# A change to a kernel

A Trainium2 kernel in raw Bass. Each change is traced through the code before it is run; then its result is given, and at the end why.

## The inputs

From the reference program:

~~~python
D_MODEL = 1024
BATCH = 1
SEQ = 256
DEPTH = 2
CTX_LEN = 256
GRID_W = 64
EPS = 1e-6
ROPE_THETA = 10000.0
Q_BLOCK = 128
M_HEADS = 4
M_DH = 96
M_WIDTH = M_HEADS * M_DH
M_CHUNK = 64
M_CONV = 3
A_HEADS = 6
A_KV = 2
A_DH = 64
A_WIDTH = A_HEADS * A_DH
L_HEADS = 4
L_NOPE = 64
L_ROPE = 32
L_QK = L_NOPE + L_ROPE
L_DV = 64
L_QRANK = 256
L_KVRANK = 128
L_WIDTH = L_HEADS * L_DV
MIX_WIDTH = M_WIDTH + A_WIDTH + L_WIDTH
IN_SIZES = (M_WIDTH, M_WIDTH, M_WIDTH, M_WIDTH, 4 * M_HEADS,
            A_WIDTH, A_KV * A_DH, A_KV * A_DH,
            L_QRANK, L_KVRANK, L_ROPE)
IN_WIDTH = sum(IN_SIZES)
D_FF = 3584
N_EXPERTS = 8
TOP_K = 2
F32 = jnp.float32
kernel_name = 'hybrid_mlstm_gqa_mla_prefix_dit'
_drawn_inputs = setup_inputs
def setup_inputs(seed: int = 0) -> dict:
    key = jax.random.key(seed)
    ks = iter(jax.random.split(key, 32))
    def nrm(shape, scale):
        return jax.random.normal(next(ks), shape, F32) * scale
    def gain(shape):
        return 1.0 + nrm(shape, 0.1)
    nd = (DEPTH + 1) // 2
    nm = DEPTH // 2
    d = D_MODEL
    gate_offset = jnp.tile(jnp.repeat(jnp.array([0.0, 3.0], F32), M_HEADS), 2)
    return {
        'x': nrm((BATCH, SEQ, d), 1.0),
        'c': nrm((BATCH, d), 1.0),
        'ctx': nrm((BATCH, CTX_LEN, d), 1.0),
        'c_ctx': nrm((d,), 1.0),
        'mod_w': nrm((DEPTH, d, 6 * d), 0.5 * d ** -0.5),
        'mod_b': nrm((DEPTH, 6 * d), 0.01),
        'norm_mix': gain((DEPTH, d)),
        'norm_ffn': gain((DEPTH, d)),
        'w_in': nrm((DEPTH, d, IN_WIDTH), d ** -0.5),
        'm_conv': nrm((DEPTH, M_CONV, 2 * M_WIDTH), M_CONV ** -0.5),
        'm_gate_b': gate_offset + nrm((DEPTH, 4 * M_HEADS), 0.5),
        'm_norm': gain((DEPTH, M_WIDTH)),
        'a_qnorm': gain((DEPTH, A_DH)),
        'a_knorm': gain((DEPTH, A_DH)),
        'l_cq_norm': gain((DEPTH, L_QRANK)),
        'l_ckv_norm': gain((DEPTH, L_KVRANK)),
        'l_wuq': nrm((DEPTH, L_QRANK, L_HEADS * L_QK), L_QRANK ** -0.5),
        'l_wukv': nrm((DEPTH, L_KVRANK, L_HEADS * (L_NOPE + L_DV)), L_KVRANK ** -0.5),
        'l_qnorm': gain((DEPTH, L_QK)),
        'l_knorm': gain((DEPTH, L_QK)),
        'w_out': nrm((DEPTH, MIX_WIDTH, d), MIX_WIDTH ** -0.5),
        'ffn_wg': nrm((nd, d, D_FF), d ** -0.5),
        'ffn_wu': nrm((nd, d, D_FF), d ** -0.5),
        'ffn_wd': nrm((nd, D_FF, d), D_FF ** -0.5),
        'moe_router': nrm((nm, d, N_EXPERTS), d ** -0.5),
        'moe_wg': nrm((nm, N_EXPERTS, d, D_FF), d ** -0.5),
        'moe_wu': nrm((nm, N_EXPERTS, d, D_FF), d ** -0.5),
        'moe_wd': nrm((nm, N_EXPERTS, D_FF, d), D_FF ** -0.5),
    }
def setup_inputs(seed=0):
    import zlib
    import numpy as np
    out = dict(_drawn_inputs(seed))
    spreads = {}
    factors = {'mod_b': 3.657,
     'm_norm': 2.774,
     'a_qnorm': 8.0,
     'a_knorm': 8.0,
     'l_cq_norm': 8.0,
     'l_ckv_norm': 6.788,
     'l_qnorm': 8.0,
     'l_knorm': 8.0}
    for name, (base, spread) in spreads.items():
        noise = np.random.default_rng([zlib.crc32(name.encode()), seed]).standard_normal(out[name].shape)
        drawn = base * np.exp(spread * noise) if base else spread * noise
        out[name] = jnp.asarray(drawn.astype(out[name].dtype))
    for name, factor in factors.items():
        out[name] = (out[name] * factor).astype(out[name].dtype)
    return out
~~~

## The kernel

This version passes the check below. Parts that the changes do not touch are left out, as marked.

~~~python
from contextlib import ExitStack
import numpy as np
import concourse.bass as bass
from concourse import mybir
F32 = mybir.dt.float32
F32R = mybir.dt.float32r
I32 = mybir.dt.int32
U32 = mybir.dt.uint32
ALU = mybir.AluOpType
ACT = mybir.ActivationFunctionType
AX = mybir.AxisListType
P = 128
NT = 4
TOK = NT * P
D = 1024
KT = D // P
EPS = 1e-6
DEPTH = 2
MH, MD = 4, 96
MW = MH * MD
AH, AKV, AD = 6, 2, 64
LH, NOPE, ROPE = 4, 64, 32
LQK = NOPE + ROPE
QRANK, KVRANK = 256, 128
FF = 3584
NE = 8
FS = 512
# ... lines 28 to 30 left out
SLOT = 4 * 512
PAIRS = 3
C_ID, C_SEL, C_MF, C_MB = 0, 128, 640, 1024
C_COSA, C_SINA, C_COSL, C_SINL = 1408, 1536, 1664, 1728
# ... lines 35 to 41 stand in the diff
    for h in range(4):
        c[h, C_SEL + h * P:C_SEL + (h + 1) * P] = 1
    t, s = np.arange(P)[:, None], np.arange(P)[None, :]
    c[:, C_MF + 128:C_MF + 256] = np.where(s <= t, 0, NEG)
# ... lines 46 to 49 left out
    rows, cols = (tok // 64).astype(np.float32), (tok % 64).astype(np.float32)
    for dim, cc, cs in ((AD, C_COSA, C_SINA), (ROPE, C_COSL, C_SINL)):
        nf = dim // 4
        inv = (np.float32(10000.0) ** (-np.arange(nf, dtype=np.float32) / np.float32(nf))).astype(np.float32)
        ar, ac = rows[:, None] * inv, cols[:, None] * inv
# ... lines 55 to 67 left out
        self.at = {}
    def add(self, name, bank):
        self.at[name] = (bank, self.count[bank])
        self.count[bank] += 1
# ... lines 72 to 74 left out
    att = [("A", h, t) for t in query_tiles(layer) for h in range(AH + LH)]
# ... lines 76 to 85 left out
def plan_banks():
    plan = BankPlan()
    for i in range(12):
        plan.add(("mod", 0, i), i % 2)
        if i:
            plan.add(("modT", 0, i - 1), 2 + (i - 1) % 2)
    plan.add(("modT", 0, 11), 3)
    pieces = modulation_pieces()
    for L in range(DEPTH):
        for k in range(KT):
            plan.add(("norm", L, "a", k), k % 4)
        for h in range(8):
            plan.add(("conv", L, h), (h + 4) % 8)
# ... lines 99 to 116 stand in the diff
                plan.add((part, L, unit), b)
            if L == 0 and unit in pieces:
                i = pieces[unit]
                if i < 12:
                    plan.add(("mod", 1, i), 3)
                if i:
                    plan.add(("modT", 1, i - 1), 4)
        gs = (0, 1) if L == 0 else (1,)
        for k in range(KT):
            plan.add(("outT", L, k), k % 4)
        for g in gs:
            for half in range(2):
                plan.add(("gateA", L, g, half), 4 + half)
# ... lines 130 to 172 left out
def build(nc, a, consts, out):
    plan = plan_banks()
# ... lines 175 to 178 left out
    with ExitStack() as ctx:
# ... lines 180 to 182 left out
        def sem(name):
            if name not in sems:
                sems[name] = ctx.enter_context(nc.semaphore(name))
            return sems[name]
# ... lines 187 to 191 left out
        def over(name, under, at, shape):
            return nc.alloc_sbuf_tensor_at(name, shape, F32R, offset=places[under] + 4 * at)
        ring = placed_sb("ring", [P, RING * SLOT])
        spare = placed_sb("spare", [P, SLOT])
        mix = placed_sb("mix", [P, 7 * SLOT])
        X = sb("X", [P, NT, D])
# ... lines 198 to 201 left out
        gains = sb("gains", [P, DEPTH, G_END])
        scr = placed_sb("scr", [P, 2048])
# ... lines 204 to 210 left out
        def view(t, at, *dims):
            n = int(np.prod(dims))
            v = t[:, at:at + n]
            if len(dims) == 1:
                return v
            if len(dims) == 2:
                return v.rearrange("p (a b) -> p a b", a=dims[0])
            return v.rearrange("p (a b c) -> p a b c", a=dims[0], b=dims[1])
        PMO = view(mix, 0, NT, 400)
        PG = view(mix, 1600, NT, 512)
        PAVCQ = view(mix, 3648, NT, 384)
        PCKV = view(mix, 5184, NT, 160)
        PMV = view(mix, 5824, NT, 384)
        QK = view(mix, 7360, 8, TOK)
        GT = view(mix, 11456, 4, TOK)
# ... lines 226 to 232 left out
        CT = view(hT, 1024, 3, TOK)
        PA = view(hT, 1024, 2, 512)
# ... lines 235 to 237 left out
        WT = view(hT, 3584, 512)
        PTM = view(mix, 1600, 512)
        XN = view(bigA, 0, NT, D)
        OROW = XN
        QR = view(bigA, 0, NT, LH, LQK)
        KR = view(bigA, 1536, NT, LH, LQK)
        rows_f = view(bigA, 3072, 2, 512)
        rows_b = view(hT, 2560, 2, 512)
        MT = view(bigB, 0, 8, TOK)
# ... lines 247 to 253 stand in the diff
        GM = view(bigA, 0, 2, P)
        SM = view(bigA, 256, 2, P)
        SMT = view(bigA, 512, 2, P)
        GBC_F = view(hT, 0, 2, D)
        SQ = view(scr, 0, NT, 512)
        SIL = view(scr, 0, 2, 512)
        H = view(scr, 1024, 512)
        SILF = view(scr, 0, NT, 512)
        MODROW = view(scr, 0, 2, 512)
        MODB = view(scr, 1024, 2, 512)
# ... lines 264 to 270 stand in the diff
        XTH, XTL = TH[:, 2:4, :].rearrange("p a (b c) -> p (a b) c", c=P), TL[:, 2:4, :].rearrange("p a (b c) -> p (a b) c", c=P)
        at_small = [0]
        def tiny(n):
# ... lines 274 to 277 left out
        cqG = tiny(6).rearrange("p (l k) -> p l k", l=2)
        ss, rs = tiny(8), tiny(4)
        gss = tiny(48)
        grs = tiny(48)
        nmax, rsum, rinv = tiny(1), tiny(4), tiny(1)
        den = tiny(2)
        dabs = tiny(2)
        stab = tiny(64).rearrange("p (k t h) -> p k t h", k=4, t=4)
        LG = tiny(16).rearrange("p (t e) -> p t e", t=2)
        RT = tiny(64).rearrange("p (k e) -> p k e", k=8)
        MX, IDXF = tiny(8), tiny(4)
# ... lines 289 to 292 left out
        OH = view(scr, 0, 2, 8)
        bank = [ctx.enter_context(nc.psum_tensor(f"bank{b}", [P, 512], F32)) for b in range(8)]
# ... lines 295 to 299 left out
        def take_out(eng, name):
            b, n = plan.at[name]
            eng.wait_ge(bank_full[b], n + 1)
            return bank[b], bank_free[b]
        def evacuated(eng, name):
            b, n = plan.at[name]
            eng.wait_ge(bank_free[b], n + 1)
# ... lines 307 to 321 left out
        def load(src, nk, n, last, pair=None):
# ... lines 323 to 337 left out
        for L in range(DEPTH):
# ... lines 339 to 384 left out
        def moe_src(e, tile):
# ... lines 386 to 388 left out
            if m == "d":
                src = w[bass.ds(e * FF + FS * j, FS), 512 * c:512 * (c + 1)]
            else:
                src = w[bass.ds(e * D + 512 * c, 512), FS * j:FS * (j + 1)]
# ... lines 393 to 405 left out
        def round_tile(act, hi, raw):
            act.activation(hi, raw, ACT.Copy).then_inc(split_hi, 1)
# ... lines 408 to 456 left out
        def modulated(eng, to, o, L, w, k, g0):
            shift, scale = (0, 1) if w == "a" else (3, 4)
            for g in range(g0, 2):
                cols = slice(256 * g, 256 * (g + 1))
                sc, sh = modT[:, L, scale, k, g:g + 1], modT[:, L, shift, k, g:g + 1]
                if eng is nc.scalar:
                    ins = eng.activation(to[:, cols], o[:, cols], ACT.Identity, scale=sc, bias=sh)
                else:
                    ins = eng.tensor_scalar(to[:, cols], o[:, cols], sc, sh, ALU.mult, ALU.add)
# ... lines 466 to 469 left out
        def _(sp):
            def fill(n):
                slot, src, nk, w = loads[n]
                if n >= RING:
                    is_free(sp, freed[n - RING])
                sp.dma_start(slot_ap(slot, nk, w), src).then_inc(slot_full[slot], 16)
# ... lines 476 to 478 left out
            with sp.Fori(1, NJ) as j:
                for i in range(6):
                    slot = (ffn_from + i) % RING
                    sp.wait_ge(split_lo, (j - 1) * 6 + (starts["ffn"] + i + 1))
                    if i < 4:
                        src = (wg, wu)[i // 2][512 * (i % 2):512 * (i % 2 + 1), bass.ds(j * FS, FS)]
                    else:
                        src = wd[bass.ds(j * FS, FS), 512 * (i % 2):512 * (i % 2 + 1)]
                    sp.dma_start(slot_ap(slot, 4, 512), src.rearrange("(k p) n -> p k n", p=P)).then_inc(slot_full[slot], 16)
# ... lines 488 to 507 left out
            over = overflow(sp)
            with sp.If(over > 0):
                experts(1)
            for t in range(2):
                sp.wait_ge(sem("out_row_ready"), t + 1)
                sp.dma_start(out[0, t * P:(t + 1) * P, :], X[:, 2 + t, :]).then_inc(sem("stored"), 16)
            sp.wait_ge(sem("stored"), 32)
        @block.gpsimd
        def _(pool):
            with nc.allow_non_contiguous_dma("small parameters"):
# ... lines 518 to 524 left out
                for L in range(DEPTH):
                    pool.dma_start(cqG[:, L, 0:2], a["l_cq_norm"][L].rearrange("(k p) -> p k", p=P)).then_inc(sem("params_loaded"), 16)
                    pool.dma_start(cqG[:, L, 2:3], a["l_ckv_norm"][L].rearrange("(k p) -> p k", p=P)).then_inc(sem("params_loaded"), 16)
                    for at, name, n in ((G_M, "m_norm", MW), (G_AQ, "a_qnorm", AD), (G_AK, "a_knorm", AD),
                                        (G_LQ, "l_qnorm", LQK), (G_LK, "l_knorm", LQK), (G_GB, "m_gate_b", 16)):
                        pool.dma_start(gains[:, L, at:at + n], a[name][L].partition_broadcast(P)).then_inc(sem("params_loaded"), 16)
# ... lines 531 to 546 left out
        def _(pe):
# ... lines 548 to 567 left out
            def product(name):
                b, n = plan.at[name]
                if n:
                    pe.wait_ge(bank_free[b], n)
                return bank[b], bank_full[b]
# ... lines 573 to 600 left out
            def project(L):
# ... lines 602 to 615 left out
                for s, (_, n) in enumerate(ROWS_OF_W):
                    rows_product([("proj", L, s, t) for t in range(NT)], range(NT), n)
            def rows_product(names, ts, n):
                banks = [product(name) for name in names]
                for half in range(2):
                    w = split_tile()
                    for t, (o, full) in zip(ts, banks):
                        for k in range(4):
                            mm = three(o[:, 0:n], features(4 * half + k, slice(t * P, (t + 1) * P)),
                                       (w[0][:, k, :], w[1][:, k, :]), half + k == 0, half + k == 4)
                        if half:
                            mm.then_inc(full, 1)
# ... lines 628 to 633 stand in the diff
                    for t in range(NT):
                        mm = pe.transpose(o[0:4, t * P:(t + 1) * P], src[:, t, :], ident)
                    mm.then_inc(full, 1)
                pe.wait_ge(sem(f"gqa_ready{L}"), 1)
                for g in range(4):
                    o, full = product(("gqaT", L, g))
# ... lines 640 to 661 stand in the diff
                    for k in range(2):
                        mm = pe.matmul(o[:, 0:LH * LQK], CT[:, k, t * P:(t + 1) * P], wq[:, k, :], start=k == 0, stop=k == 1)
# ... lines 664 to 669 stand in the diff
                    for t in range(NT):
                        mm = pe.transpose(o[0:LQK, t * P:(t + 1) * P], (QR if g < 4 else KR)[:, t, g % 4, :], ident)
                    mm.then_inc(full, 1)
            def heads(L):
                for g in range(4):
                    evacuated(pe, ("gqaT", L, g))
                for g in range(8):
                    evacuated(pe, ("mlaH", L, g))
                pe.wait_ge(sem(f"qk_ready{L}"), 2)
                def scores(u):
                    kind, h, t = u
                    nk = 256 if t < 2 else TOK
                    rows = slice(t * P, (t + 1) * P)
                    if kind == "A":
# ... lines 684 to 692 left out
                    for i, (part, mask) in enumerate((("CF", C_MF), ("CB", C_MB))):
# ... lines 694 to 697 left out
                        pe.matmul(o[:, nk - 256:nk], ident, cst[:, m0:m0 + 256], start=False, stop=True).then_inc(full, 1)
                    o, full = product(("S", L, u))
                    pe.matmul(o[:, 0:nk], QK[0:MD, h, rows], QK[0:MD, 4 + h, 0:nk], start=True, stop=True).then_inc(full, 1)
                def turn(u, n):
                    kind, h, t = u
                    src = PA[:, n % 2, :] if kind == "A" else WT
# ... lines 704 to 816 left out
            def experts(p):
# ... lines 818 to 829 left out
                def expert(e):
                    at = [0]
# ... lines 832 to 918 left out
            over = overflow(pe)
# ... lines 920 to 922 left out
        def _(act):
            step = sem("act_step")
            steps = [0]
            def then(ins):
                steps[0] += 1
                ins.then_inc(step, 1)
                act.wait_ge(step, steps[0])
            def sqrt_of(L, name, v):
                act.wait_ge(sem(f"{name}_mean{L}"), 1)
                act.activation(v, v, ACT.Sqrt).then_inc(sem(f"{name}_root{L}"), 1)
            def norm(L, w):
# ... lines 934 to 938 left out
                for t in range(2 * g0, NT):
                    act.activation(bigB[:, t * D:(t + 1) * D], X[:, t, :], ACT.Square, accum_out=ss[:, t:t + 1]).then_inc(sem(f"squares_{L}{w}"), 1)
# ... lines 941 to 948 left out
                if (L, w) == (1, "f"):
                    for k in range(0, KT, 2):
                        o, free = take_out(act, ("norm", L, w, k))
                        modulated(act, HT[:, k, :], o, L, w, k, g0).then_inc(free, 1)
                    return
                for k in range(KT):
                    if k > 1:
                        act.wait_ge(sem(f"features_{L}{w}"), k - 1)
                    o, free = take_out(act, ("norm", L, w, k))
                    modulated(act, TMPK[:, k % 2, :], o, L, w, k, g0).then_inc(free, 1)
# ... lines 959 to 961 left out
            act.dma_start(cvec[:, :, 0], a["c_ctx"].rearrange("(k p) -> p k", p=P), allow_slow_non_contiguous=True).then_inc(sem("cvec_loaded"), 16)
            act.dma_start(X[:, 0:2, :], a["ctx"][0].rearrange("(t p) d -> p t d", p=P)).then_inc(sem("x_loaded"), 16)
            act.dma_start(X[:, 2:4, :], a["x"][0].rearrange("(t p) d -> p t d", p=P)).then_inc(sem("x_loaded"), 16)
# ... lines 965 to 970 stand in the diff
                        o, _ = take_out(act, ("conv", L, h))
                        act.activation(QK[0:MD, h, :], o[0:MD, :], ACT.Identity, scale=convw[:, L, h, 1:2]).then_inc(sem(f"middle_tap{L}"), 1)
                    static_split("ScalarE", starts["in", L] + 2 * c + 3)
                for s, w in enumerate(ROWS_OF_W):
                    more = s + 1 < len(ROWS_OF_W)
                    if more:
                        static_split("ScalarE", starts["in", L] + 2 * s + 6)
                    for t in (0, 2):
                        o, free = take_out(act, ("proj", L, s, t))
                        if w == W_GQA:
                            to, src = paired(t, o)
                            act.activation(to, src, ACT.Copy)
                            act.activation(PG[:, t, 384:512], o[:, 384:512], ACT.Copy).then_inc(free, 1)
                        else:
# ... lines 985 to 1020 stand in the diff
                act.activation(SQ[:, :, 0:384].rearrange("p t (h d) -> p t h d", h=LH), QR[:, :, :, :], ACT.Square).then_inc(sem(f"mla_squares{L}"), 1)
                act.wait_ge(sem(f"mla_squares_read{L}"), 1)
                act.activation(SQ[:, :, 0:256].rearrange("p t (h d) -> p t h d", h=LH), KR[:, :, :, 0:64], ACT.Square).then_inc(sem(f"mla_squares{L}"), 1)
                sqrt_of(L, "mla", grs[:, 0:48])
                for g in range(0, 8, 2):
                    o, free = take_out(act, ("mlaH", L, g))
                    act.activation(MT[0:LQK, g, :], o[0:LQK, :], ACT.Copy).then_inc(free, 1)
            def heads(L):
                count = {"A": 0, "M": 0}
                before = {"A": None, "M": None}
                def turned(u):
# ... lines 1032 to 1034 left out
                    act.activation((PT if kind == "A" else PTM)[:, 0:nk], o[:, 0:nk], ACT.Copy).then_inc(free, 1)
                for u in mixer_units(L):
# ... lines 1037 to 1047 left out
                    else:
                        if n:
                            act.wait_ge(sem(f"weights_ready{L}"), n)
                        for i, (part, e) in enumerate((("CF", EF), ("CB", EB))):
                            o, free = take_out(act, (part, L, u))
                            act.activation(e[:, 0:nk], o[:, 0:nk], ACT.Exp, bias=stab[:, i, t, h:h + 1]).then_inc(free, 1)
# ... lines 1054 to 1058 left out
            def out_project(L):
# ... lines 1060 to 1063 left out
                act.activation(SQ[:, t0:NT, 0:MW], OROW[:, t0:NT, 0:MW], ACT.Square).then_inc(sem(f"mlstm_squares{L}"), 1)
# ... lines 1065 to 1069 left out
                for k in range(KT):
                    o, _ = take_out(act, ("outT", L, k))
                    act.activation(HH[:, k, t0 * P:], o[:, t0 * P:], ACT.Copy).then_inc(sem(f"mix_rounded{L}"), 1)
# ... lines 1073 to 1076 left out
            def spread(L, kind, to):
                for g in groups(L):
                    for half in range(2):
                        o, free = take_out(act, (kind, L, g, half))
                        act.activation(to[:, g, 512 * half:512 * (half + 1)], o[:, :], ACT.Copy).then_inc(free, 1)
            def ffn():
                def step(j, more):
                    for i in range(6):
# ... lines 1085 to 1089 left out
                        if i == 3:
                            for f in range(4):
                                b, n = ffn_at("U", j, f)
                                act.wait_ge(bank_free[b], n + 1)
                                act.activation(TH[:, f, :], SILF[:, f, :], ACT.Copy).then_inc(sem("hidden_rounded"), 1)
# ... lines 1095 to 1101 left out
            def experts(p):
                def gathered(half, b, n):
                    act.wait_ge(bank_full[b], n + 1)
                    for k in range(4):
                        f = 4 * half + k
                        ins = act.activation(XTF[:, f, :], bank[b][:, k * P:(k + 1) * P], ACT.Identity,
                                             scale=modT[:, 1, 4, f, 1:2], bias=modT[:, 1, 3, f, 1:2])
                    ins.then_inc(bank_free[b], 1)
                def expert(e, more):
                    def turned(j):
                        b, n = moe_at(p, e, "HT", j)
                        act.wait_ge(bank_full[b], n + 1)
                        act.activation(TH[:, 0, :], bank[b][:, :], ACT.Copy).then_inc(sem("expert_rounded"), 1)
                    for i, (m, j, c) in enumerate(tiles):
# ... lines 1116 to 1131 left out
                        if (m, j) == ("d", NJ - 1):
                            b, n = moe_at(p, e, "Y", c)
                            act.wait_ge(bank_full[b], n + 1)
                            act.activation(YROW[:, 512 * c:512 * (c + 1)], bank[b][:, :], ACT.Copy).then_inc(bank_free[b], 1)
# ... lines 1136 to 1163 left out
            over = overflow(act)
# ... lines 1165 to 1168 left out
        def _(dve):
            step = sem("dve_step")
            steps = [0]
            def then(ins):
                steps[0] += 1
                ins.then_inc(step, 1)
                dve.wait_ge(step, steps[0])
            def mean(L, name, dst, src, n):
                then(dve.tensor_scalar(dst, src, 1.0 / n, EPS, ALU.mult, ALU.add)) if name is None else \
                    dve.tensor_scalar(dst, src, 1.0 / n, EPS, ALU.mult, ALU.add).then_inc(sem(f"{name}_mean{L}"), 1)
            def rstd(L, name, v):
                dve.wait_ge(sem(f"{name}_root{L}"), 1)
                then(dve.reciprocal(v, v))
            dve.wait_ge(sem("consts_loaded"), 16)
            then(dve.memset(rt[:, :, :, :], 0.0))
            def modulation(L, i):
# ... lines 1185 to 1191 left out
                if i:
                    s, half = (i - 1) // 2, (i - 1) % 2
                    o, free = take_out(dve, ("modT", L, i - 1))
                    src = o[:, 0:8].rearrange("p (k g) -> p k g", g=2)
                    dst = modT[:, L, s, 4 * half:4 * half + 4, :]
                    if s in (1, 4):
                        g = normG[:, L, s // 4, 4 * half:4 * half + 4].unsqueeze(2).broadcast_to([P, 4, 2])
                        ins = dve.scalar_tensor_tensor(out=dst, in0=src, scalar=1.0, in1=g, op0=ALU.add, op1=ALU.mult)
                    else:
                        ins = dve.tensor_copy(dst, src)
                    ins.then_inc(free, 1)
            def norm(L, w):
# ... lines 1204 to 1207 left out
                for t in range(2 * g0, NT):
                    dve.tensor_scalar(XN[:, t, :], X[:, t, :], rs[:, t:t + 1], None, ALU.mult).then_inc(sem(f"normed_{L}{w}"), 1)
# ... lines 1210 to 1212 left out
                elif L == 0:
                    for i in range(PAIRS):
                        static_split(rest, first + i)
                if (L, w) == (1, "f"):
                    for k in range(1, KT, 2):
                        o, free = take_out(dve, ("norm", L, w, k))
                        modulated(dve, HT[:, k, :], o, L, w, k, g0).then_inc(free, 1)
                    return
                for k in range(KT):
                    evacuated(dve, ("norm", L, w, k))
                    then(dve.tensor_copy(HH[:, k, :], TMPK[:, k % 2, :]))
                    dve.tensor_tensor(HL[:, k, :], TMPK[:, k % 2, :], HH[:, k, :].bitcast(F32), ALU.subtract)\
                        .then_inc(sem(f"features_{L}{w}"), 1)
# ... lines 1226 to 1231 stand in the diff
                    for h in range(4 * c, 4 * c + 4):
                        dve.wait_ge(sem(f"middle_tap{L}"), h + 1)
                        o, free = take_out(dve, ("conv", L, h))
                        src, dst = o[0:MD, :].rearrange(two, s=2), QK[0:MD, h, :].rearrange(two, s=2)
                        then(dve.scalar_tensor_tensor(out=dst[:, :, 1:256], in0=src[:, :, 0:255], scalar=convw[:, L, h, 0:1],
                                                      in1=dst[:, :, 1:256], op0=ALU.mult, op1=ALU.add))
                        dve.scalar_tensor_tensor(out=dst[:, :, 0:255], in0=src[:, :, 1:256], scalar=convw[:, L, h, 2:3],
                                                 in1=dst[:, :, 0:255], op0=ALU.mult, op1=ALU.add).then_inc(free, 1)
                    static_split(rest, starts["in", L] + 2 * c + 3)
                for s, w in enumerate(ROWS_OF_W):
                    more = s + 1 < len(ROWS_OF_W)
                    if more:
                        static_split(rest, starts["in", L] + 2 * s + 6)
                    for t in (1, 3):
                        o, free = take_out(dve, ("proj", L, s, t))
                        if w == W_GQA:
                            dve.tensor_copy(*paired(t, o))
                            dve.tensor_copy(PG[:, t, 384:512], o[:, 384:512]).then_inc(free, 1)
                        else:
# ... lines 1251 to 1256 stand in the diff
                    for q in range(2):
                        sin = cst[:, sin_at + i * dim:sin_at + (i + 1) * dim].rearrange("p (a b c) -> p a b c", a=2, b=2)[:, :, q, :]
                        xo = x.rearrange("p h (a b c) -> p h a b c", a=2, b=2)[:, :, :, 1 - q, :]
                        to = tm.rearrange("p h (a b c) -> p h a b c", a=2, b=2)[:, :, :, q, :]
                        for half in range(2):
                            ins = dve.tensor_tensor(to[:, :, half, :], xo[:, :, half, :],
                                                    sin[:, half, :].unsqueeze(1).broadcast_to([P, heads_n, dim // 4]), ALU.mult)
                    then(ins)
# ... lines 1265 to 1273 stand in the diff
                g = gtmp[:, :, :].rearrange("p t (d h) -> p t d h", d=2)
                for d in range(2):
                    ins = dve.scalar_tensor_tensor(out=g[:, :, d, :], in0=f[:, :, d, :], scalar=-1.0, in1=f[:, :, d, :],
                                                   op0=ALU.mult, op1=ALU.min)
                ins.then_inc(sem(f"gate_negated{L}"), 1)
                dve.wait_ge(sem(f"gate_log{L}"), 1)
                lf = LF[:, :, :].rearrange("p t (d h) -> p t d h", d=2)
                for d in range(2):
# ... lines 1282 to 1296 stand in the diff
                        ins = dve.tensor_tensor(heads_v[:, t, h0:h1, :], heads_v[:, t, h0:h1, :],
                                                gains[:, L, at:at + AD].unsqueeze(1).broadcast_to([P, h1 - h0, AD]), ALU.mult)
                then(ins)
                rope(lambda t: PG[:, t, :].rearrange("p (h d) -> p h d", d=AD), AD, C_COSA, C_SINA, 8,
# ... lines 1301 to 1308 stand in the diff
                    parts = ((0, 512),) if d == 0 else ((0, 256), (256, 512))
                    def seg(x, lo, hi):
                        return x[:, lo:hi] if d == 0 else x[:, lo:hi][:, ::-1]
                    for n, (lo, hi) in enumerate(parts):
                        init = 0.0 if n == 0 else rows[0:4, 0, 0:1]
                        then(dve.tensor_tensor_scan(seg(rows[0:4, 0, :], lo, hi), ones.broadcast_to([4, hi - lo]),
                                                    seg(fo[0:4, :], lo, hi), init, ALU.mult, ALU.add))
                    dve.tensor_copy(rinv[0:4, 0:1], fo[0:4, 0:1]).then_inc(f_free, 1)
                    dve.tensor_tensor(crow[0:4, d, :], io[0:4, :], rows[0:4, 0, :], ALU.subtract).then_inc(i_free, 1)
                    evacuated(dve, ("gateT", L, ki))
                    for n, (lo, hi) in enumerate(parts):
                        init = 0.0 if n == 0 else rows[0:4, 1, 0:1]
# ... lines 1321 to 1348 stand in the diff
                    dve.tensor_copy(KR[:, t, :, 64:96], PCKV[:, t, 128:160].unsqueeze(1).broadcast_to([P, LH, ROPE]))
                    dve.tensor_copy(KR[:, t, :, 0:64], kv[:, :, 0:64])
                    dve.tensor_copy(VM[:, t, :, :], kv[:, :, 64:128]).then_inc(free, 1)
                dve.wait_ge(sem(f"mla_squares{L}"), 1)
                sq = SQ[:, :, 0:384].rearrange("p t (h d) -> p t h d", h=LH)
                th = "p (t h) -> p t h"
                dve.tensor_reduce(gss[:, 0:16].rearrange(th, t=NT), sq[:, :, :, 0:64], AX.X, ALU.add)
                dve.tensor_reduce(gss[:, 16:32].rearrange(th, t=NT), sq[:, :, :, 64:96], AX.X, ALU.add)\
                    .then_inc(sem(f"mla_squares_read{L}"), 1)
                dve.wait_ge(sem(f"mla_squares{L}"), 2)
                sk = SQ[:, :, 0:256].rearrange("p t (h d) -> p t h d", h=LH)
                then(dve.tensor_reduce(gss[:, 32:48].rearrange(th, t=NT), sk, AX.X, ALU.add))
                dve.tensor_scalar(grs[:, 0:16], gss[:, 0:16], 1.0 / NOPE, EPS, ALU.mult, ALU.add)
# ... lines 1362 to 1366 left out
                for x, n, at in ((QR[:, :, :, 0:64], 64, 0), (QR[:, :, :, 64:96], 32, 16), (KR[:, :, :, 0:64], 64, 32)):
                    r = grs[:, at:at + 16].rearrange(th, t=NT)
                    for t in range(NT):
                        ins = dve.tensor_tensor(x[:, t], x[:, t], r[:, t, :].unsqueeze(2).broadcast_to([P, LH, n]), ALU.mult)
                then(ins)
                for t in range(NT):
                    dve.tensor_tensor(QR[:, t], QR[:, t], gains[:, L, G_LQ:G_LQ + LQK].unsqueeze(1).broadcast_to([P, LH, LQK]), ALU.mult)
                    ins = dve.tensor_tensor(KR[:, t, :, 0:64], KR[:, t, :, 0:64],
# ... lines 1375 to 1378 left out
                dve.tensor_copy(den[:, 0:1], grs[:, 0:1]).then_inc(sem(f"mla_ready{L}"), 1)
                for g in range(1, 8, 2):
                    o, free = take_out(dve, ("mlaH", L, g))
                    dve.tensor_copy(MT[0:LQK, g, :], o[0:LQK, :]).then_inc(free, 1)
            def heads(L):
# ... lines 1384 to 1395 left out
                for u in mixer_units(L):
# ... lines 1397 to 1399 left out
                    if kind == "A":
                        o, _ = take_out(dve, ("S", L, u))
                        dve.tensor_reduce(nmax[:, 0:1], o[:, 0:nk], AX.X, ALU.max, negate=True).then_inc(sem(f"row_max{L}"), 1)
# ... lines 1403 to 1427 left out
            def out_project(L):
# ... lines 1429 to 1436 left out
                for t in range(nt):
                    v = OROW[:, t0 + t, 0:MW].rearrange("p (h d) -> p h d", h=MH)
                    ins = dve.tensor_tensor(v, v, grs[:, 4 * t:4 * t + 4].unsqueeze(2).broadcast_to([P, MH, MD]), ALU.mult)
# ... lines 1440 to 1454 left out
                for c in range(2):
# ... lines 1456 to 1458 left out
                    for t in query_tiles(L):
# ... lines 1460 to 1462 left out
                        ins = dve.tensor_tensor(X[:, t, cols], X[:, t, cols], TMPX[:, t % 2, :], ALU.add)
                        if t % 2:
                            then(ins) if (c, t) != (1, NT - 1) else None
                ins.then_inc(sem(f"x_updated_{L}f"), 1)
            def ffn():
# ... lines 1468 to 1500 left out
                for t in range(NT):
                    then(dve.tensor_tensor(YACC[:, t, :], YACC[:, t, :], GBC_F[:, t // 2, :], ALU.mult))
                    ins = dve.tensor_tensor(X[:, t, :], X[:, t, :], YACC[:, t, :], ALU.add)
                ins.then_inc(sem("x_updated_1a"), 1)
            def route():
# ... lines 1506 to 1520 left out
                for t in range(2):
                    for c in range(2):
                        ins = dve.tensor_scalar(OH[:, c, :], iota, IDXF[:, 2 * t + c:2 * t + c + 1], None, ALU.is_equal)
# ... lines 1524 to 1536 left out
            def experts(p):
                def one_hot(dst, e, weight):
                    for t in range(2):
                        ins = dve.tensor_scalar(dst[:, t, :], cst[:, C_IOTA + p * P:C_IOTA + (p + 1) * P],
# ... lines 1541 to 1601 left out
            def finish():
                for half in range(2):
                    evacuated(dve, ("gateF", 1, 1, half))
                for t in range(2):
                    then(dve.tensor_tensor(ACC[:, t, :], ACC[:, t, :], GBC_F[:, 1, :], ALU.mult))
                    dve.tensor_tensor(X[:, 2 + t, :], X[:, 2 + t, :], ACC[:, t, :], ALU.add).then_inc(sem("out_row_ready"), 1)
# ... lines 1608 to 1625 left out
            over = overflow(dve)
# ... lines 1627 to 1649 left out
~~~

## The check

Each version is built for the chip and then run in the instruction-level simulator with its race detector on. The run must end, and the outputs must be finite and agree with the reference within bounds. A version can fail by a data race, a semaphore race, a deadlock, NaN or inf, wrong values, a read of memory that it has not written, or a refusal by the build. The simulator fills memory that was never written with NaN and refuses most reads of bytes that still belong to an earlier tile.

## Change 1, to the kernel above

~~~diff
--- before.py
+++ after.py
@@ -35,7 +35,7 @@
 C_TRI, C_ONE, C_IOTA, C_END = 1792, 1920, 2048, 2304
 G_M, G_AQ, G_AK, G_LQ, G_LK, G_GB, G_END = 0, 384, 448, 512, 608, 704, 720
 W_Q, W_K, W_OG, W_GQA, W_AVCQ, W_CKV, W_MV = (0, 384), (384, 384), (1152, 400), (1552, 512), (2064, 384), (2448, 160), (768, 384)
-ROWS_OF_W = (W_OG, W_GQA, W_AVCQ, W_CKV, W_MV)
+ROWS_OF_W = (W_AVCQ, W_CKV, W_OG, W_GQA, W_MV)
 def constants():
     c = np.zeros((P, C_END), np.float32)
     c[:, C_ID:C_ID + P] = np.eye(P)
@@ -99,18 +99,18 @@
         for s in range(len(ROWS_OF_W)):
             for t in range(NT):
                 plan.add(("proj", L, s, t), 4 * ((s + 1) % 2) + t)
+        for g in range(3):
+            plan.add(("mlaT", L, g), g)
         for g in range(4):
             plan.add(("gateT", L, g), 4 + g)
         for g in range(4):
             plan.add(("gqaT", L, g), g)
-        plan.add(("stab", L), 7)
-        for g in range(3):
-            plan.add(("mlaT", L, g), 4 + g)
         for t in range(NT):
             plan.add(("mlaq", L, t), 2 * (t % 2))
             plan.add(("mlakv", L, t), 2 * (t % 2) + 1)
+        plan.add(("stab", L), 7)
         for g in range(8):
-            plan.add(("mlaH", L, g), g)
+            plan.add(("mlaH", L, g), (g + 4) % 8)
         for unit in mixer_units(L):
             for part, b in ((("S", 0), ("T", 1), ("O", 2)) if unit[0] == "A" else
                             (("CF", 3), ("CB", 4), ("S", 5), ("T", 6), ("O", 7))):
@@ -247,7 +247,7 @@
         YACC = view(bigA, 0, NT, D)
         GBC_A = view(mix, 0, 2, D)
         TMPX = view(mix, 2048, 2, 512)
-        TMPK = view(mix, 12288, 2, 512)
+        TMPK = view(scr, 0, 2, 512)
         ACC = view(bigB, 0, 2, D)
         XTF = view(bigB, 2048, KT, P)
         YROW = view(bigB, 3072, D)
@@ -264,7 +264,7 @@
         ident = cst[:, C_ID:C_ID + P]
         HH, HL = over("HH", "hT", 0, [P, KT, TOK]), over("HL", "bigB", 0, [P, KT, TOK])
         TH, TL = over("TH", "mix", 12288, [P, NT, 512]), over("TL", "spare", 0, [P, NT, 512])
-        pairs = {"A": (over("WAH", "spare", 0, [P, SLOT]), over("WAL", "scr", 0, [P, SLOT])),
+        pairs = {"A": (over("WAH", "spare", 0, [P, SLOT]), over("WAL", "mix", 11456, [P, SLOT])),
                  "B": (over("WBH", "bigA", 0, [P, SLOT]), over("WBL", "bigA", SLOT, [P, SLOT]))}
         for i in range(PAIRS):
             pairs[i] = (over(f"W{i}H", "mix", 2 * SLOT * i, [P, SLOT]), over(f"W{i}L", "mix", 2 * SLOT * i + SLOT, [P, SLOT]))
@@ -628,6 +628,13 @@
                     if not half:
                         mm.then_inc(tile_used, 1)
             def prepare(L):
+                pe.wait_ge(sem(f"latent_ready{L}"), 1)
+                for g in range(3):
+                    o, full = product(("mlaT", L, g))
+                    for t in range(NT):
+                        src = PAVCQ[:, t, 128 + g * P:128 + (g + 1) * P] if g < 2 else PCKV[:, t, 0:P]
+                        mm = pe.transpose(o[:, t * P:(t + 1) * P], src, ident)
+                    mm.then_inc(full, 1)
                 pe.wait_ge(sem(f"gates_ready{L}"), 1)
                 for g, src in enumerate((GA[:, :, 0:4], LF[:, :, 0:4], GA[:, :, 8:12], LF[:, :, 4:8])):
                     o, full = product(("gateT", L, g))
@@ -640,22 +647,6 @@
                     for t in range(NT):
                         mm = pe.transpose(o[:, t * P:(t + 1) * P], PG[:, t, g * P:(g + 1) * P], ident)
                     mm.then_inc(full, 1)
-                pe.wait_ge(sem(f"stabilisers{L}"), 2)
-                o, full = product(("stab", L))
-                for k, (rows, r) in enumerate(((rows_f, 1), (rows_b, 1), (rows_f, 0), (rows_b, 0))):
-                    for t in range(NT):
-                        mm = pe.transpose(o[:, 16 * k + 4 * t:16 * k + 4 * t + 4], rows[0:4, r, t * P:(t + 1) * P],
-                                          ident[0:4, 0:4])
-                mm.then_inc(full, 1)
-                pe.wait_ge(sem(f"latent_ready{L}"), 1)
-                for g in range(3):
-                    o, full = product(("mlaT", L, g))
-                    for t in range(NT):
-                        src = PAVCQ[:, t, 128 + g * P:128 + (g + 1) * P] if g < 2 else PCKV[:, t, 0:P]
-                        mm = pe.transpose(o[:, t * P:(t + 1) * P], src, ident)
-                    mm.then_inc(full, 1)
-                for g in range(3):
-                    evacuated(pe, ("mlaT", L, g))
                 wq, wkv = tile(), tile()
                 for t in range(NT):
                     o, full = product(("mlaq", L, t))
@@ -664,6 +655,13 @@
                     mm.then_inc(full, 1)
                     o, full = product(("mlakv", L, t))
                     pe.matmul(o[:, :], CT[:, 2, t * P:(t + 1) * P], wkv[:, 0, :], start=True, stop=True).then_inc(full, 1)
+                pe.wait_ge(sem(f"stabilisers{L}"), 2)
+                o, full = product(("stab", L))
+                for k, (rows, r) in enumerate(((rows_f, 1), (rows_b, 1), (rows_f, 0), (rows_b, 0))):
+                    for t in range(NT):
+                        mm = pe.transpose(o[:, 16 * k + 4 * t:16 * k + 4 * t + 4], rows[0:4, r, t * P:(t + 1) * P],
+                                          ident[0:4, 0:4])
+                mm.then_inc(full, 1)
                 pe.wait_ge(sem(f"mla_ready{L}"), 1)
                 for g in range(8):
                     o, full = product(("mlaH", L, g))
@@ -965,6 +963,7 @@
             act.wait_ge(sem("cvec_loaded"), 32)
             act.activation(cvec[:, :, :], cvec[:, :, :], ACT.Silu).then_inc(sem("cvec_ready"), 1)
             def project(L):
+                work = {W_CKV: square_latents, W_OG: log_sigmoid, W_GQA: square_gqa}
                 for c in range(2):
                     static_split("ScalarE", starts["in", L] + 2 * c + 2)
                     for h in range(4 * c, 4 * c + 4):
@@ -985,36 +984,47 @@
                             act.activation(PROJ[w][:, t, :], o[:, 0:w[1]], ACT.Copy).then_inc(free, 1)
                     if more:
                         static_split("ScalarE", starts["in", L] + 2 * s + 7)
-            def prepare(L):
+                    if s == 0:
+                        silu_of_convolutions(L)
+                    elif w in work:
+                        work[w](L)
+            def silu_of_convolutions(L):
+                for h in (4 + 2, 4 + 3):
+                    evacuated(act, ("conv", L, h))
                 for c in range(2):
-                    evacuated(act, ("conv", L, 4 + 3))
-                    evacuated(act, ("conv", L, 4 + 2))
                     act.activation(QK[0:MD, 4 * c:4 * c + 4, :], QK[0:MD, 4 * c:4 * c + 4, :], ACT.Silu).then_inc(sem(f"qk_ready{L}"), 1)
+            def square_latents(L):
+                for t in (1, 3):
+                    for w in (W_AVCQ, W_CKV):
+                        evacuated(act, ("proj", L, ROWS_OF_W.index(w), t))
+                act.activation(SQ[:, :, 0:256], PAVCQ[:, :, 128:384], ACT.Square)
+                act.activation(SQ[:, :, 256:416], PCKV[:, :, :], ACT.Square).then_inc(sem(f"latent_squares{L}"), 1)
+                sqrt_of(L, "latent", grs[:, 0:12])
+            def log_sigmoid(L):
                 act.wait_ge(sem(f"gate_negated{L}"), 1)
                 then(act.activation(gtmp[:, :, :], gtmp[:, :, :], ACT.Exp))
                 act.activation(gtmp[:, :, :], gtmp[:, :, :], ACT.Ln, bias=1.0).then_inc(sem(f"gate_log{L}"), 1)
+            def square_gqa(L):
                 for t in (1, 3):
-                    evacuated(act, ("proj", L, 1, t))
+                    evacuated(act, ("proj", L, ROWS_OF_W.index(W_GQA), t))
+                act.wait_ge(sem(f"latent_rotated{L}"), 1)
                 act.activation(SQ[:, :, :], PG[:, :, :], ACT.Square).then_inc(sem(f"gqa_squares{L}"), 1)
-                sqrt_of(L, "gqa", grs[:, 0:32])
-                for t in (1, 3):
-                    evacuated(act, ("proj", L, 2, t))
-                    evacuated(act, ("proj", L, 3, t))
-                act.wait_ge(sem(f"gqa_ready{L}"), 1)
-                act.activation(SQ[:, :, 0:256], PAVCQ[:, :, 128:384], ACT.Square)
-                act.activation(SQ[:, :, 256:416], PCKV[:, :, :], ACT.Square).then_inc(sem(f"latent_squares{L}"), 1)
-                sqrt_of(L, "latent", grs[:, 0:12])
+                sqrt_of(L, "gqa", grs[:, 16:48])
+            def prepare(L):
+                for g in range(3):
+                    o, free = take_out(act, ("mlaT", L, g))
+                    act.activation(CT[:, g, :], o[:, :], ACT.Identity, scale=cqG[:, L, g:g + 1]).then_inc(free, 1)
+                for g in range(4):
+                    o, free = take_out(act, ("gqaT", L, g))
+                    act.activation(GT[:, g, :], o[:, :], ACT.Copy).then_inc(free, 1)
+                for t in range(NT):
+                    o, free = take_out(act, ("mlaq", L, t))
+                    act.activation(QR[:, t, :, :], o[:, 0:LH * LQK].rearrange("p (h d) -> p h d", h=LH), ACT.Copy).then_inc(free, 1)
                 o, free = take_out(act, ("stab", L))
                 act.activation(stab[:, :, :, :], o[:, 0:64].rearrange("p (k t h) -> p k t h", k=4, t=4), ACT.Copy, scale=-1.0)\
                     .then_inc(free, 1)
                 evacuated(act, ("stab", L))
                 act.activation(stab[:, 2:4, :, :], stab[:, 2:4, :, :], ACT.Exp).then_inc(sem(f"stab_exp{L}"), 1)
-                for g in range(3):
-                    o, free = take_out(act, ("mlaT", L, g))
-                    act.activation(CT[:, g, :], o[:, :], ACT.Identity, scale=cqG[:, L, g:g + 1]).then_inc(free, 1)
-                for t in range(NT):
-                    o, free = take_out(act, ("mlaq", L, t))
-                    act.activation(QR[:, t, :, :], o[:, 0:LH * LQK].rearrange("p (h d) -> p h d", h=LH), ACT.Copy).then_inc(free, 1)
                 for t in range(NT):
                     evacuated(act, ("mlaq", L, t))
                     evacuated(act, ("mlakv", L, t))
@@ -1226,6 +1236,7 @@
                 if w == "a":
                     static_split(rest, first + 1)
             def project(L):
+                work = {W_CKV: norm_latents, W_OG: gates, W_GQA: norm_gqa}
                 two = "p (s t) -> p s t"
                 for c in range(2):
                     static_split(rest, starts["in", L] + 2 * c + 2)
@@ -1251,6 +1262,8 @@
                             dve.tensor_copy(PROJ[w][:, t, :], o[:, 0:w[1]]).then_inc(free, 1)
                     if more:
                         static_split(rest, starts["in", L] + 2 * s + 7)
+                    if w in work:
+                        work[w](L)
             def rope(xs, dim, cos_at, sin_at, heads_n, tmp):
                 for i in range(2):
                     x, tm = xs(2 + i), tmp(i)
@@ -1265,9 +1278,9 @@
                     cos = cst[:, cos_at + i * dim:cos_at + (i + 1) * dim].unsqueeze(1).broadcast_to([P, heads_n, dim])
                     then(dve.tensor_tensor(x, x, cos, ALU.mult))
                     then(dve.tensor_tensor(x, x, tm, ALU.add))
-            def prepare(L):
+            def gates(L):
                 for t in range(NT):
-                    evacuated(dve, ("proj", L, 0, t))
+                    evacuated(dve, ("proj", L, ROWS_OF_W.index(W_OG), t))
                 bias = gains[:, L, G_GB:G_GB + 16].unsqueeze(1).broadcast_to([P, NT, 16])
                 then(dve.tensor_tensor(GA[:, :, :], PMO[:, :, 384:400], bias, ALU.add))
                 f = GA[:, :, :].rearrange("p t (d x h) -> p t d x h", d=2, x=2)[:, :, :, 1, :]
@@ -1282,15 +1295,16 @@
                     ins = dve.scalar_tensor_tensor(out=lf[:, :, d, :], in0=f[:, :, d, :], scalar=0.0, in1=g[:, :, d, :],
                                                    op0=ALU.min, op1=ALU.subtract)
                 ins.then_inc(sem(f"gates_ready{L}"), 1)
+            def norm_gqa(L):
                 dve.wait_ge(sem(f"gqa_squares{L}"), 1)
                 then(dve.tensor_reduce(gss[:, 0:32].rearrange("p (t h) -> p t h", t=NT),
                                        SQ[:, :, :].rearrange("p t (h d) -> p t h d", d=AD), AX.X, ALU.add))
-                mean(L, "gqa", grs[:, 0:32], gss[:, 0:32], AD)
-                rstd(L, "gqa", grs[:, 0:32])
+                mean(L, "gqa", grs[:, 16:48], gss[:, 0:32], AD)
+                rstd(L, "gqa", grs[:, 16:48])
                 for t in range(NT):
-                    evacuated(dve, ("proj", L, 1, t))
+                    evacuated(dve, ("proj", L, ROWS_OF_W.index(W_GQA), t))
                 heads_v = PG[:, :, :].rearrange("p t (h d) -> p t h d", d=AD)
-                then(dve.tensor_tensor(heads_v, heads_v, grs[:, 0:32].rearrange("p (t h) -> p t h", t=NT).unsqueeze(3)
+                then(dve.tensor_tensor(heads_v, heads_v, grs[:, 16:48].rearrange("p (t h) -> p t h", t=NT).unsqueeze(3)
                                        .broadcast_to([P, NT, 8, AD]), ALU.mult))
                 for h0, h1, at in ((0, AH, G_AQ), (AH, 8, G_AK)):
                     for t in range(NT):
@@ -1301,8 +1315,30 @@
                      lambda i: SQ[:, i, :].rearrange("p (h d) -> p h d", d=AD))
                 then(dve.tensor_copy(den[:, 0:1], grs[:, 0:1]))
                 dve.tensor_copy(den[:, 1:2], grs[:, 0:1]).then_inc(sem(f"gqa_ready{L}"), 1)
+            def norm_latents(L):
+                dve.wait_ge(sem(f"latent_squares{L}"), 1)
+                dve.tensor_reduce(gss[:, 0:4], SQ[:, :, 0:256], AX.X, ALU.add)
+                dve.tensor_reduce(gss[:, 4:8], SQ[:, :, 256:384], AX.X, ALU.add)
+                then(dve.tensor_reduce(gss[:, 8:12], SQ[:, :, 384:416], AX.X, ALU.add))
+                dve.tensor_scalar(grs[:, 0:4], gss[:, 0:4], 1.0 / QRANK, EPS, ALU.mult, ALU.add)
+                dve.tensor_scalar(grs[:, 4:8], gss[:, 4:8], 1.0 / KVRANK, EPS, ALU.mult, ALU.add)
+                mean(L, "latent", grs[:, 8:12], gss[:, 8:12], ROPE)
+                rstd(L, "latent", grs[:, 0:12])
+                for t in range(NT):
+                    evacuated(dve, ("proj", L, ROWS_OF_W.index(W_AVCQ), t))
+                    evacuated(dve, ("proj", L, ROWS_OF_W.index(W_CKV), t))
+                for x, n, at in ((PAVCQ[:, :, 128:384], 256, 0), (PCKV[:, :, 0:128], 128, 4), (PCKV[:, :, 128:160], 32, 8)):
+                    ins = dve.tensor_tensor(x, x, grs[:, at:at + 4].unsqueeze(2).broadcast_to([P, NT, n]), ALU.mult)
+                ins.then_inc(sem(f"latent_ready{L}"), 1)
+                dve.wait_ge(sem(f"latent_ready{L}"), 1)
+                kr = PCKV[:, :, 128:160]
+                then(dve.tensor_tensor(kr, kr, gains[:, L, G_LK + 64:G_LK + 96].unsqueeze(1).broadcast_to([P, NT, ROPE]), ALU.mult))
+                rope(lambda t: PCKV[:, t, 128:160].unsqueeze(1), ROPE, C_COSL, C_SINL, 1,
+                     lambda i: SQ[:, i, 0:32].unsqueeze(1))
+                then(dve.tensor_copy(den[:, 0:1], grs[:, 0:1]))
+                dve.tensor_copy(den[:, 1:2], grs[:, 0:1]).then_inc(sem(f"latent_rotated{L}"), 1)
+            def prepare(L):
                 ones = cst[0:4, C_ONE:C_ONE + 1]
-                parts_f = [(slice(0, 512), None)]
                 for d, (rows, ki, kf) in enumerate(((rows_f, 0, 1), (rows_b, 2, 3))):
                     fo, f_free = take_out(dve, ("gateT", L, kf))
                     io, i_free = take_out(dve, ("gateT", L, ki))
@@ -1321,28 +1357,6 @@
                         c = seg(crow[0:4, d, :], lo, hi)
                         then(dve.tensor_tensor_scan(seg(rows[0:4, 1, :], lo, hi), c, c, init, ALU.max, ALU.max))
                     dve.tensor_tensor(rows[0:4, 0, :], rows[0:4, 0, :], rows[0:4, 1, :], ALU.add).then_inc(sem(f"stabilisers{L}"), 1)
-                for g in range(4):
-                    o, free = take_out(dve, ("gqaT", L, g))
-                    dve.tensor_copy(GT[:, g, :], o[:, :]).then_inc(free, 1)
-                dve.wait_ge(sem(f"latent_squares{L}"), 1)
-                dve.tensor_reduce(gss[:, 0:4], SQ[:, :, 0:256], AX.X, ALU.add)
-                dve.tensor_reduce(gss[:, 4:8], SQ[:, :, 256:384], AX.X, ALU.add)
-                then(dve.tensor_reduce(gss[:, 8:12], SQ[:, :, 384:416], AX.X, ALU.add))
-                dve.tensor_scalar(grs[:, 0:4], gss[:, 0:4], 1.0 / QRANK, EPS, ALU.mult, ALU.add)
-                dve.tensor_scalar(grs[:, 4:8], gss[:, 4:8], 1.0 / KVRANK, EPS, ALU.mult, ALU.add)
-                mean(L, "latent", grs[:, 8:12], gss[:, 8:12], ROPE)
-                rstd(L, "latent", grs[:, 0:12])
-                for t in range(NT):
-                    evacuated(dve, ("proj", L, 2, t))
-                    evacuated(dve, ("proj", L, 3, t))
-                for x, n, at in ((PAVCQ[:, :, 128:384], 256, 0), (PCKV[:, :, 0:128], 128, 4), (PCKV[:, :, 128:160], 32, 8)):
-                    ins = dve.tensor_tensor(x, x, grs[:, at:at + 4].unsqueeze(2).broadcast_to([P, NT, n]), ALU.mult)
-                ins.then_inc(sem(f"latent_ready{L}"), 1)
-                dve.wait_ge(sem(f"latent_ready{L}"), 1)
-                kr = PCKV[:, :, 128:160]
-                then(dve.tensor_tensor(kr, kr, gains[:, L, G_LK + 64:G_LK + 96].unsqueeze(1).broadcast_to([P, NT, ROPE]), ALU.mult))
-                rope(lambda t: PCKV[:, t, 128:160].unsqueeze(1), ROPE, C_COSL, C_SINL, 1,
-                     lambda i: SQ[:, i, 0:32].unsqueeze(1))
                 for t in range(NT):
                     o, free = take_out(dve, ("mlakv", L, t))
                     kv = o[:, :].rearrange("p (h d) -> p h d", h=LH)
~~~

### Trace

1. Hunks in order.
   - `ROWS_OF_W`: order becomes AVCQ, CKV, OG, GQA, MV.
   - Bank plan: `mlaT` to banks 0-2 before `gateT`; `stab` (bank 7) after `mlaq`/`mlakv`; `mlaH` to `(g + 4) % 8`.
   - `TMPK`: mix 12288 to scr 0. `WAL`: scr to mix 11456.
   - PE `prepare`: `mlaT` first, `stab` after `mlakv`, three `evacuated(pe, ("mlaT"...))` removed.
   - ScalarE: `silu_of_convolutions`, `square_latents`, `log_sigmoid`, `square_gqa` called inside `project`; gqa statistics to `grs[:, 16:48]`; ScalarE evacuates `gqaT`.
   - VectorE: `norm_latents`, `gates`, `norm_gqa` called inside `project`; new semaphore `latent_rotated`; `gqaT` copies removed.

2. Bank order. `proj` s=0..4 takes banks 4-7, 0-3, 4-7, 0-3, 4-7. PE then issues `mlaT` (0,1,2), `gateT` (4-7), `gqaT` (0-3), `mlaq` t=0..3 (0,2,0,2), `mlakv` (1,3,1,3), `stab` (7), `mlaH` (4-7, 0-3). The plan adds names in that same order, so each `n` equals the earlier uses of its bank. Each name has one evacuator: `mlaT`, `gqaT`, `mlaq`, `stab` on ScalarE, `gateT` and `mlakv` on VectorE, `mlaH` split even/odd. Counts agree.

3. Does PE read `CT` before ScalarE wrote it, now that the `mlaT` waits are gone? `product(("gqaT", L, g))` for g=0,1,2 waits `bank_free[b] >= n`, with n counting the `mlaT` use of banks 0, 1, 2. Those increments sit on the `CT` activations. The `mlaq` matmuls follow, so `CT` is ordered.

4. Space. `WAL` is mix 11456..13504, inside 14336. `QK` ends at 11456. `GT` is exactly 11456..13504; ScalarE writes it after `gqaT`, which PE issues after its last projection matmul, and matmuls complete in program order. `W2L` is mix 10240..12288 and `TH` starts at 12288, both overlapping `WAL`, but they belong to the feed-forward. `WAH` already overlaps `TL`, which shares `TH`'s use, in `spare`. The split body's waits are left out; nothing printed shows a fault.

5. `TMPK` at scr 0..1024 against `MODROW`: PE transposes `MODROW` for modT 11 before the norm transposes whose banks gate the `TMPK` writes. Against `SQ`: `square_latents` follows projection results that need all features, hence all `TMPK` reads. Against `SILF`: its products also come after the features. Closed.

6. Can the new interleaving deadlock? ScalarE after s=1 waits for VectorE's s=0 and s=1 evacuations, squares, then waits `latent_mean`. VectorE after s=1 finishes its part of split 9, whose hi half ScalarE issued before the squares, then waits `latent_squares`. After s=2 ScalarE waits `gate_negated`, and VectorE reaches `gates` needing only s=2 evacuations of both engines. After s=3 ScalarE waits `latent_rotated`, posted by VectorE before its s=2 work. In `prepare`, VectorE does the stabilisers from `gateT` first, then `mlakv`; ScalarE does `mlaT`, `gqaT`, `mlaq`, `stab`. No cycle.

7. Statistics. `gss[:, 0:32]` is rewritten by VectorE after the latents have used it, past a `then`. `grs[:, 0:12]` and `grs[:, 16:48]` are disjoint. The `den` copies read `grs[:, 0:1]`, written by the latent phase. Scratch: `square_gqa` overwrites `SQ`, which the latent rope used; `latent_rotated` orders that.

8. Who wrote what `square_latents` reads? For s=1 ScalarE itself writes `PROJ[w][:, t, :]` for t=0,2, into `PCKV`, incrementing `bank_free[0]` and `bank_free[2]`. Its stream for s=1 is: split 8, copy t=0, copy t=2, split 9, waits, Square of `PAVCQ`, Square of `PCKV`. The waits are `for t in (1, 3): ... evacuated(act, ("proj", L, ROWS_OF_W.index(w), t))`: banks 5, 7, 1, 3, all VectorE increments. Does any of them prove that the copy of `PCKV[:, 2, :]` completed?
   - VectorE evacuates s=1 t=1,3 after `take_out`, which waits on PE only, and after its share of split 8. The hi half of split 8 precedes the two copies in ScalarE's stream.
   - PE's s=1 products need the s=0 tenants or conv tenants of their banks, not the s=1 copies.
   - Split 9 waits for data and for a free pair; its printed part `round_tile` only increments `split_hi`. The rest of the body is left out.
   - `sqrt_of` waits after the Squares.
   So no printed semaphore covers the t=0 and t=2 copies.

9. Was that read covered before by something since removed? Earlier, the latent Squares came after `then(act.activation(gtmp..., ACT.Exp))`, whose wait is on a later ScalarE instruction than the copies; with the FIFO queue, the Skill's account of ScalarE, that wait served as the fence. The GQA case had it too, plus the reuse of banks 0-3 by a later `take_out`. Now `log_sigmoid` runs after s=2, behind `square_latents`. The fence no longer lies between copy and read.

10. `PAVCQ` t=0,2 is different: those copies precede the hi rounding of tile 8, whose `split_hi` VectorE waits on before its s=1 evacuations, so they look ordered. The exposed read is `PCKV`.

11. The same question for `square_gqa` (s=3). Copies of `PG[:, 0]` and `PG[:, 2]` go to banks 0 and 2, then split 13, then waits for t=1,3 and `latent_rotated`, posted by VectorE after s=1. None shows the s=3 copies complete. The `then` in `log_sigmoid` precedes them. A second instance.

12. Does program order on the engine suffice? The Trainium skill (VectorE: DVE Perf Modes) says a same-engine read-after-write is not made safe by the pipeline flush, reports stale reads for a ScalarE case too, and says an intervening VectorE operation can hide it. Here a rounding may intervene, so silicon might be right, yet a semaphore edge is absent. The kernel itself fences such reads: `evacuated(act, ("stab", L))` after its own write, and `evacuated(act, ("mlaq", L, t))` for every t.

13. Weighing. Banks, waits, scratch and `CT` close. What stays open is ScalarE's Square of `PCKV[:, 0]` and `PCKV[:, 2]` after its own copies with no completion wait, met first in layer 0, then `PG` in `square_gqa`. The hidden split body could contain a fence, which leaves room for a pass. The forecast is a data race on `PCKV` reported in layer 0.

Verdict before the run: it fails with a data race (chance of passing: 36 in 100).

### Result

The version failed with a data race.

~~~text
RaceCondition: Single-core race (core 0)
READ(mix) without proper synchronization with prior op WRITE(mix) which is Activation instruction #48, but this READ is only synchronized with Activation instructions through #47.
Prior Instruction I-7339 : ACT Activation wait:S[bank_full0]>=10 out=[dt.float32@mix_set+5184:[[14336, 128], [1, 160]]] in=[dt.float32@bank0_set:[[512, 128], [1, 160]], 0, 1, 0] func=ActivationFunctionType.Copy  update:S[bank_free0]++1
Current Instruction I-7350 : ACT Activation out=[dt.float32@scr_set+256:[[2048, 128], [512, 4], [1, 160]]] in=[dt.float32@mix_set+5184:[[14336, 128], [1, 640]], 0, 1, 0] func=ActivationFunctionType.Square  update:S[latent_squares0]++1
~~~

## Trying a fix

Steps 8 to 11 found this: I-7339 is the t=0 copy into `PCKV` at mix 5184, and I-7350 the Square, synchronized only through Activation #47. `square_latents` and `square_gqa` must wait for all four evacuations, including ScalarE's own t=0 and t=2.

~~~diff
--- before.py
+++ after.py
@@ -995,5 +995,5 @@
                     act.activation(QK[0:MD, 4 * c:4 * c + 4, :], QK[0:MD, 4 * c:4 * c + 4, :], ACT.Silu).then_inc(sem(f"qk_ready{L}"), 1)
             def square_latents(L):
-                for t in (1, 3):
+                for t in range(NT):
                     for w in (W_AVCQ, W_CKV):
                         evacuated(act, ("proj", L, ROWS_OF_W.index(w), t))
@@ -1006,5 +1006,5 @@
                 act.activation(gtmp[:, :, :], gtmp[:, :, :], ACT.Ln, bias=1.0).then_inc(sem(f"gate_log{L}"), 1)
             def square_gqa(L):
-                for t in (1, 3):
+                for t in range(NT):
                     evacuated(act, ("proj", L, ROWS_OF_W.index(W_GQA), t))
                 act.wait_ge(sem(f"latent_rotated{L}"), 1)
~~~

Every copy into `PAVCQ`, `PCKV` and `PG` ends in an increment of `bank_free`, and both Squares now wait for all of them. The added waits count ScalarE increments issued earlier, and a later increment of the same bank follows on ScalarE itself, so neither a deadlock nor a semaphore race should arise. The remaining risk is a second fault hidden by the first, chiefly `WAL` in its new place, whose later tenants are partly left out. Chance of passing: 77 in 100.

The patched version passed the check.

The pass confirms that the patch cures the reported race, which only the loop in `square_latents` concerns; the patched version was not run on a chip. It keeps the change and gives up none of its moves. The forecast's "Every copy" is false: for `PG`, `act.activation(to, src, ACT.Copy)` carries no increment, and the next copy's increment covers it. By step 10, the added `PAVCQ` waits look redundant, though that rests on left-out lines of the split. The `PG` hunk was not tested alone, so its need is unproven.

## Why change 1 failed

The deciding rule comes from the message: program order on ScalarE does not order a read after a write there. Before the change, `then(act.activation(gtmp[:, :, :], gtmp[:, :, :], ACT.Exp))` stood between copies and Squares, and its wait covered both.

Harm on a chip is unclear. The VectorE page measures stale same-engine reads, one on ScalarE, but says one intervening VectorE operation removes them. Here other ScalarE instructions lie between.

The trace in hindsight. The forecast of the first run was right. Steps 8 and 9 decided it, and both conclusions hold.

Step 8 has one false phrase: s=1 products "need the s=0 tenants or conv tenants of their banks". They use banks 0-3, whose preceding tenants are only conv h=4..7; the s=0 products sit in banks 4-7. The conclusion stands.

The result settles the doubt over the hidden body of split 9: it supplies no fence for the reported copy. It also agrees with step 10, since `PAVCQ` was not the pair reported.

Step 11's second instance on `PG` was not run by itself; the patched version also waits there for all four t. Step 4 rested on left-out split lines, and the pass of the patched version reports no fault there.

To carry over. When a read is moved earlier on the engine that wrote part of its operand, check that each of that engine's own writes to the bytes read is covered by an explicit drain, or by a wait that its completion, or that of a later compute instruction on the engine, must come before; the wait may also be reached through another engine. Then list which waits the read used to stand behind.
